# A change to a kernel

A Trainium2 kernel in raw Bass. Each change is traced through the code before it is run; then its result is given, and at the end why.

## The inputs

From the reference program:

~~~python
D_MODEL = 2048
BATCH = 1
SEQ = 256
DEPTH = 1
MIX_WIDTH = D_MODEL
DIFF_WIDTH = MIX_WIDTH // 2
MLA_WIDTH = MIX_WIDTH - DIFF_WIDTH
DH_DIFF = 64
DV_DIFF = 2 * DH_DIFF
H_DIFF = DIFF_WIDTH // DV_DIFF
QK_NOPE = 128
QK_ROPE = 64
QK_HEAD = QK_NOPE + QK_ROPE
V_MLA = 128
H_MLA = MLA_WIDTH // V_MLA
Q_LORA = 512
KV_LORA = 256
ROPE_THETA = 10000.0
D_FF = ((8 * D_MODEL + 3 * 256 - 1) // (3 * 256)) * 256
REL_BUCKETS = 32
REL_MAX_DIST = 128
Q_BLOCK = 128
EPS = 1e-6
Q_DIFF_COLS = H_DIFF * 2 * DH_DIFF
K_DIFF_COLS = H_DIFF * 2 * DH_DIFF
V_DIFF_COLS = H_DIFF * DV_DIFF
IN_COLS = Q_DIFF_COLS + K_DIFF_COLS + V_DIFF_COLS + Q_LORA + KV_LORA + QK_ROPE
MIX_WIDTH_2 = D_MODEL
GROUP_WIDTH = MIX_WIDTH_2 // 4
HEAD_DIM = 128
N_HEADS_PER_MIXER = GROUP_WIDTH // HEAD_DIM
CHUNK = 128
SHORT_CONV = 3
CONFORMER_CONV = 31
POOL_WINDOWS = (2, 4, 8, 16)
POOL_GROUP = GROUP_WIDTH // len(POOL_WINDOWS)
D_FF_2 = ((8 * D_MODEL // 3 + 255) // 256) * 256
PLE_DIM = 256
def setup_inputs(seed=0):
    out = dict(first_inputs(seed))
    for name, value in second_inputs(seed + 1).items():
        if name != "x":
            out[name + "_2"] = value
    return out
def setup_inputs(seed=0):
    import zlib
    import numpy as np
    out = dict(_drawn_inputs(seed))
    spreads = {}
    factors = {'g_norm1': 8.0,
     'g_q_diff': 8.0,
     'g_k_diff': 8.0,
     'lambda_vecs': 8.0,
     'g_subln': 24.021,
     'g_q_a': 8.0,
     'g_kv_a': 8.0,
     'g_q_mla': 8.0,
     'g_k_mla': 8.0,
     'g_norm2': 7.48,
     'sgu_ln_g_2': 49.6,
     'sgu_ln_b_2': 200.0,
     'sgu_b_2': 37.192,
     'cf_conv_b_2': 86.373,
     'cf_ln_g_2': 200.0,
     'cf_ln_b_2': 200.0,
     'norm_ple_g_2': 200.0,
     'norm_mix_g_2': 5.242,
     'pool_w_2': 3.689,
     'pool_scale_2': 8.0,
     'norm_ffn_g_2': 8.0,
     'p_2': 8.0,
     'w_ple_gate_2': 8.0,
     'w_ple_proj_2': 8.0}
    for name, (base, spread) in spreads.items():
        noise = np.random.default_rng([zlib.crc32(name.encode()), seed]).standard_normal(out[name].shape)
        drawn = base * np.exp(spread * noise) if base else spread * noise
        out[name] = __import__('jax').numpy.asarray(drawn.astype(out[name].dtype))
    for name, factor in factors.items():
        out[name] = (out[name] * factor).astype(out[name].dtype)
    return out
~~~

## The kernel

This version passes the check below. Parts that the changes do not touch are left out, as marked.

~~~python
import math
from contextlib import ExitStack
import concourse.bass as bass
import numpy as np
from concourse import mybir
F32 = mybir.dt.float32
F32R = mybir.dt.float32r
I32 = mybir.dt.int32
ALU = mybir.AluOpType
ACT = mybir.ActivationFunctionType
AX = mybir.AxisListType
P = 128
S = 256
TT = S // P
D = 2048
KT = D // P
NW = 512
PK = 2
UP = KT // PK
DFF = 5632
FFN_STEPS = DFF // NW
RAW, SPLIT = 6, 3
HEADS = 8
DH = 64
NOPE, ROPE, QK = 128, 64, 192
VW = 128
# ... lines 27 to 30 left out
QUARTERS = 4
# ... lines 32 to 38 left out
AHEAD = SPLIT
# ... lines 40 to 72 left out
FIRST, PIECES = stages()
LO_DVE = FIRST["ffn1"] + UP
LO_MIX, LO_POOL = FIRST["in2"] + 6, FIRST["ffn2"] + UP
# ... lines 76 to 87 left out
def in1_piece(p):
    if p < UP * IN1_QUARTERED:
        quarter, rest = p // (2 * IN1_QUARTERED), p % (2 * IN1_QUARTERED)
# ... lines 91 to 100 left out
LATE, LATE_TILES = 1, 4
# ... lines 102 to 106 left out
AUX = {"cols": (8, 9, 10, 11, 15, 16), "cq": 12, "ckv": 14, "mix1": 17, "gate": 25, "gate2": 29, "h2": 33, "in2": 41, "conf": 49, "pool": 52, "pool_w": 54, "su": 60, "ffn2": 66, "p": 74, "ple": 75}
OPERANDS = {"h1": 0, "cq": 8, "ckv": 10, "mix1": 11, "h2": 19}
def aux_bank(b):
    if b in AUX["cols"][:QUARTERS]:
        return 6
    return 4 + b % (3 if b < AUX["mix1"] else 4)
def aux_before(b):
    return next((k for k in range(b - 1, -1, -1) if aux_bank(k) == aux_bank(b)), None)
def build(nc, io):
    with ExitStack() as ctx:
        def sem(name):
            return ctx.enter_context(nc.semaphore(name))
# ... lines 119 to 126 left out
        fm_hi = at("fm_hi", 68, [P, KT, S], F32R)
        fm_lo = at("fm_lo", 84, [P, KT, S], F32R)
        fm_t = at("fm_t", 84, [P, KT, S])
        gate = at("gate", 100, [P, D])
# ... lines 131 to 141 left out
        gain2 = at("gain2", 110.8125, [P, KT])
        shift2 = at("shift2", 110.875, [P, KT])
# ... lines 144 to 176 left out
        bias = at("bias", 201, [P, 2, TT, S])
        turn = at("turn", 205, [P, 4, TT, ROPE // 2 * 2])
        rope_t = at("rope_t", 174, [P, 2, HEADS * ROPE // 2])
        stage = at("stage", 189, [P, 4, PK * S])
# ... lines 181 to 187 left out
        evac2 = at("evac2", 197, [P, TT, NW])
# ... lines 189 to 209 left out
        emb = at("emb", 130, [P, TT, D])
        emb_t = at("emb_t", 146, [P, 2, TT, NW])
        final_g = at("final_g", 100, [P, D])
        result = at("result", 154, [P, TT, D])
        ps = ctx.enter_context(nc.psum_tensor("ps", [P, 8, NW], F32))
        raw_landed = [sem(f"raw_landed{i}") for i in range(RAW)]
        hi_ready, lo_ready, pieces_used = sem("hi_ready"), sem("lo_ready"), sem("pieces_used")
        ada_landed = [sem(f"ada_landed{i}") for i in range(ADA)]
        ada_used, rows_ready, c_ready = sem("ada_used"), sem("rows_ready"), sem("c_ready")
        gated, h1_ready, lo_dve = sem("gated"), sem("h1_ready"), sem("lo_dve")
        unit_read, down_read = sem("unit_read"), sem("down_read")
        aux_filled, aux_drained = sem("aux_filled"), sem("aux_drained")
# ... lines 222 to 228 stand in the diff
        qkv_read, squares = sem("qkv_read"), sem("squares")
        lat_ready, qk_ready, mla_ready = sem("lat_ready"), sem("qk_ready"), sem("mla_ready")
        heads_turned, heads_copied, logits_done = sem("heads_turned"), sem("heads_copied"), sem("logits_done")
        maxes, exps_done, mix_ready = sem("maxes"), sem("exps_done"), sem("mix_ready")
        mix_turned, mix_copied, pv_done, pv_read = sem("mix_turned"), sem("mix_copied"), sem("pv_done"), sem("pv_read")
        bias_landed = [sem("bias_landed0"), sem("bias_landed1")]
        bias_used = sem("bias_used")
        tanh_done, hidden_ready, hidden_turned = sem("tanh_done"), sem("hidden_ready"), sem("hidden_turned")
        hid_hi_ready, hid_lo_ready = sem("hid_hi_ready"), sem("hid_lo_ready")
        out_landed = sem("out_landed")
        y_ready, sub_ready, sub_squared = sem("y_ready"), sem("sub_ready"), sem("sub_squared")
        pool_step, silu_step = sem("pool_step"), sem("silu_step")
        x_ready, x_cols, x_squared = sem("x_ready"), sem("x_cols"), sem("x_squared")
        block2_landed, sgu_masked, p_landed, final_landed = sem("block2_landed"), sem("sgu_masked"), sem("p_landed"), sem("final_landed")
        conf_ready, conf_padded, conf_centred = sem("conf_ready"), sem("conf_padded"), sem("conf_centred")
        sq_ready, conf_y, conf_silu = sem("sq_ready"), sem("conf_y"), sem("conf_silu")
        gelu_in, gelu_tanh, v_ready, su_ready = sem("gelu_in"), sem("gelu_tanh"), sem("v_ready"), sem("su_ready")
        short_ready, pooled_ready = sem("short_ready"), sem("pooled_ready")
        part_ready, part_hi, part_lo = sem("part_ready"), sem("part_hi"), sem("part_lo")
        tap_done, emb_tanh = sem("tap_done"), sem("emb_tanh")
        last_act, last_dve = sem("last_act"), sem("last_dve")
        block = ctx.enter_context(nc.Block())
        def sp_block2(sp, piece):
            def units(name, view, order):
                for n, u in enumerate(order):
                    for j in range(UP):
                        p = FIRST[name] + n * UP + j
                        if name == "in2" and (n, j) == (0, RAW):
                            sp.wait_ge(x_cols, 4)
                            for dst, key in ((sgu_g, "sgu_ln_g_2"), (sgu_b, "sgu_ln_b_2")):
                                sp.dma_start(dst[:, :], bass.AP(io[key].tensor, 0, [[0, P], [1, NW]])).then_inc(block2_landed, 16)
# ... lines 260 to 282 left out
        def sp_ffn(sp, piece, name, g_view, u_view, d_view, between=None):
            f = FIRST[name]
            for m in range(2 * UP):
                if m == RAW and between:
                    between()
                piece(f + m, (f + m) % RAW, (g_view, u_view)[m // UP], m % UP, 0)
            with sp.Fori(0, FFN_STEPS - 1) as i:
                for m in range(24):
                    p = i * 24 + f + 16 + m
                    slot = (f + 16 + m) % RAW
                    if m < 16:
                        piece(p, slot, (g_view, u_view)[m // UP], m % UP, i + 1)
# ... lines 295 to 307 left out
        def _(sp):
# ... lines 309 to 312 left out
            def weights(p):
# ... lines 314 to 323 left out
                else:
                    u, j = (p - FIRST["out1"]) // UP, (p - FIRST["out1"]) % UP
                    piece(p, p % RAW, io["w_out"], j, u)
            def bias_load(h):
                for t in range(TT):
                    src = bass.AP(io["rel_bias"].tensor, h * P * 2 * S + S - 1 - t * P, [[2 * S - 1, P], [1, S]])
                    sp.dma_start(bias[:, h % 2, t, :], src).then_inc(bias_landed[h % 2], 16)
# ... lines 331 to 340 left out
            sp.dma_start(gate[:, :], bass.AP(io["b_ada"].tensor, 2 * D, [[0, P], [1, D]])).then_inc(gate_landed, 16)
# ... lines 342 to 346 left out
        def act_block2(env, operand_hi, squares_x, operand_while):
            act, split, splits, split_body = env
            f, o = FIRST["in2"], FIRST["out2"]
            following = [f + AHEAD + LATE]
            def his(end):
                splits(following[0], end)
                following[0] = end
            def z_unit(n):
                u = IN2_ORDER[n]
                act.wait_ge(pieces_used, f + UP * (n + 1))
                act.wait_ge(unit_read, N_OUT1 + n)
                for t in range(TT):
                    bank = ps[:, 2 * ((N_OUT1 + n) % 2) + t, :]
                    if u == 6:
                        last = act.activation(glu[:, t, :], bank, ACT.Tanh, scale=x_half[:, t:t + 1])
                        continue
                    if u < 2:
                        act.activation(work[:, t, u * NW:(u + 1) * NW], bank, ACT.Square, scale=x_rstd[:, t:t + 1])
                    last = act.activation(z[:, t, u * NW:(u + 1) * NW], bank, ACT.Copy, scale=x_rstd[:, t:t + 1])
                last.then_inc(unit_read, 1)
            def gelu(t):
                act.wait_ge(gelu_in, t + 1)
                act.activation(work[:, t, :], work[:, t, :], ACT.Tanh, scale=GELU_C * 0.044715).then_inc(gelu_tanh, 1)
# ... lines 370 to 377 left out
            for k in range(2):
                act.wait_ge(aux_filled, AUX["conf"] + k + 1)
                act.activation(padded[:, 2 * k:2 * k + 2, 30:30 + S],
                               ps[:, aux_bank(AUX["conf"] + k), :].rearrange("p (e t) -> p e t", e=2), ACT.Copy).then_inc(conf_padded, 1)
            act.wait_ge(conf_padded, 2)
            for b in range(4):
                act.activation(conv[:, b, :], padded[:, b, 0:S], ACT.Identity, scale=col_c[:, b:b + 1],
                               bias=col_b[:, 44 + b:45 + b]).then_inc(tap_done, 1)
# ... lines 386 to 388 left out
            for k in range(2):
                act.wait_ge(aux_filled, AUX["pool"] + k + 1)
                act.activation(pooled[:, 2 * k:2 * k + 2, :].rearrange("p k t -> p (k t)"), ps[:, aux_bank(AUX["pool"] + k), :], ACT.Copy)\
# ... lines 392 to 395 left out
            for k in range(2):
                act.wait_ge(aux_filled, AUX["pool_w"] + k + 1)
                for e in range(2):
                    g = 2 * k + e
                    last = act.activation(mix_part(3)[:, g, :], ps[:, aux_bank(AUX["pool_w"] + k), e * S:(e + 1) * S], ACT.Copy,
                                          scale=col_b[:, 48 + g:49 + g])
# ... lines 402 to 413 left out
            for k in range(2):
                act.wait_ge(aux_filled, AUX["su"] + k + 1)
                act.activation(mix_part(0)[:, 2 * k:2 * k + 2, :].rearrange("p k t -> p (k t)"), ps[:, aux_bank(AUX["su"] + k), :], ACT.Copy,
                               scale=0.5).then_inc(part_hi, 1)
# ... lines 418 to 424 left out
            act.activation(mix_part(1), part[:, 0, :, :], ACT.Copy).then_inc(part_hi, 1)
            his(o + 11)
            act.wait_ge(conf_y, 1)
            for b in range(4):
                last = act.activation(part[:, 1, b, :], conv[:, b, :], ACT.Tanh, scale=col_half[:, b:b + 1], bias=col_half[:, 4 + b:5 + b])
# ... lines 430 to 432 left out
            act.activation(mix_part(2), part[:, 1, :, :], ACT.Copy, scale=0.5).then_inc(part_hi, 1)
            his(o + 2 * UP + AHEAD)
            operand_while(FIRST["out2"], UP, 4, AUX["ffn2"], col_b[:, 0:16], ahead=True)
            operand_hi(p_hi, unit_gain, 1, AUX["p"])
            act_ffn(env, "ffn2", FFN_STEPS, operand_while)
            splits(FIRST["ple_p"] + AHEAD, FIRST["ple_g"] + AHEAD)
            g = FIRST["ple_g"]
            for u in range(4):
                splits(g + UP * u + AHEAD, g + UP * (u + 1) + AHEAD)
                act.wait_ge(pieces_used, g + UP * (u + 1))
                if u >= 2:
                    act.wait_ge(x_cols, 12 + u - 1)
                for t in range(TT):
                    last = act.activation(emb_t[:, u % 2, t, :], ps[:, 2 * ((35 + u) % 2) + t, :], ACT.Tanh, scale=x_half[:, t:t + 1])
# ... lines 447 to 451 left out
            act.activation(result[:, 0, 0:1024], result[:, 0, 0:1024], ACT.Copy, scale=x_rstd[:, 0:1]).then_inc(last_act, 1)
        def act_ffn(env, name, done, operand_while):
            act, split, splits, split_body = env
            f = FIRST[name]
            def gate_tanh(j, used):
                act.wait_ge(pieces_used, used)
                if done:
                    for t in range(TT):
                        last = act.activation(silu_t[:, t, :], ps[:, t, :], ACT.Tanh, scale=x_half[:, t:t + 1])
                else:
                    last = act.activation(silu_t[:, :, :], ps[:, 0:2, :], ACT.Tanh, scale=0.5)
                last.then_inc(tanh_done, 1)
            def hidden_hi(n):
# ... lines 465 to 471 stand in the diff
            splits(f + UP + AHEAD, f + 2 * UP + AHEAD)
            with act.Fori(0, FFN_STEPS - 1) as i:
                hidden_hi(i + done + 1)
                split_body(i, f + 2 * UP + AHEAD, 24, range(8))
                gate_tanh(i, i * 24 + f + 24)
                split_body(i, f + 2 * UP + AHEAD, 24, range(8, 24))
            hidden_hi(done + FFN_STEPS)
            p = f + 16 + 24 * (FFN_STEPS - 1)
            if done:
                operand_while(p, 2, 8, AUX["ple"], col_b[:, 16:32], False)
            else:
                operand_while(p, 2, 0, AUX["in2"], col_a[:, 112:128])
        @block.scalar
        def _(act):
            def split(p, slot, hi_slot, rounds, width=NW):
                act.wait_ge(raw_landed[slot], rounds)
                if not isinstance(p, int) or p >= SPLIT:
                    act.wait_ge(pieces_used, p - SPLIT + 1)
                act.activation(w_hi[:, hi_slot, :, 0:width], raw[:, slot, :, 0:width], ACT.Copy).then_inc(hi_ready, 1)
            def splits(a, b, width=NW):
                for p in range(a, min(b, PIECES)):
                    split(p, p % RAW, p % SPLIT, 16 * (p // RAW + 1), width)
            def split_body(i, a, body, which):
# ... lines 495 to 510 stand in the diff
                cols = slice(u * NW, (u + 1) * NW)
                for t in range(TT):
                    last = act.activation(y[:, t, cols], x[:, t, cols], ACT.Square, accum_out=x_sq[:, 4 * t + u:4 * t + u + 1])
                last.then_inc(x_squared, 1)
            def operand_while(p, unit_pieces, before, bank, gain, late=True, ahead=False):
                if not ahead:
                    splits(p + AHEAD, p + 2 * unit_pieces + AHEAD)
                for u in range(4):
                    squares_x(before, u)
                    operand_hi(fm_hi, gain, 2 * u + 2, bank, 2 * u)
                    if u < 2:
                        splits(p + (2 + u) * unit_pieces + AHEAD, p + (3 + u) * unit_pieces + AHEAD)
                    if u == 2 and late:
                        splits(p + 4 * unit_pieces + AHEAD, p + 4 * unit_pieces + AHEAD + LATE)
            def scale_x(n):
                act.wait_ge(rstd_ready, n)
                for q in range(4):
                    act.activation(y[:, 0, q * NW:(q + 1) * NW], x[:, 0, q * NW:(q + 1) * NW], ACT.Copy,
                                   scale=rstd[:, 0:1]).then_inc(y_scaled, 1)
            act_ffn_env = (act, split, splits, split_body)
            act.dma_start(c_in[:, :], io["c"]).then_inc(c_landed, 16)
            act.dma_start(columns[:, :], io["cols"]).then_inc(small_landed, 16)
# ... lines 533 to 535 left out
            act.activation(c_tanh[:, :], c_in[:, :], ACT.Tanh, scale=0.5).then_inc(c_tanh_ready, 1)
# ... lines 537 to 541 left out
            for q in range(4):
                for t, done in enumerate((y_scaled, y_ready)):
                    act.activation(y[:, t, q * NW:(q + 1) * NW], x[:, t, q * NW:(q + 1) * NW], ACT.Copy,
                                   scale=rstd[:, t:t + 1]).then_inc(done, 1)
# ... lines 546 to 548 left out
            def copy_rows(group, dst):
                act.wait_ge(ada_used, ADA_FIRST[group + 1])
                act.activation(dst, ps[:, ADA_BANK, :], ACT.Copy).then_inc(rows_ready, 1)
            def h1_hi(quarter):
                for k in (2 * quarter, 2 * quarter + 1):
                    act.wait_ge(h1_ready, k + 1)
                    act.activation(fm_hi[:, 2 * k:2 * k + 2, :], fm_t[:, 2 * k:2 * k + 2, :], ACT.Copy).then_inc(stage_hi, 1)
            part_splits(0, AHEAD)
            act.wait_ge(lam_ready, 2)
            act.activation(lam[:, 0:2], lam[:, 2:4], ACT.Exp).then_inc(lam_exp, 1)
            for g in range(QUARTERS):
                copy_rows(g, mod_rows[:, g, :])
                h1_hi(g)
                part_splits(6 * g + AHEAD, 6 * g + 6 + AHEAD)
            part_splits(24 + AHEAD, 32 + AHEAD)
            operand_hi(cq_hi, col_b[:, 64:68], 2, AUX["cq"])
            operand_hi(ckv_hi, col_b[:, 68:70], 1, AUX["ckv"])
            part_splits(32 + AHEAD, 48 + AHEAD)
            copy_rows(G_SHIFT2, mod_rows[:, 0, :])
            act.wait_ge(unit_read, 6)
            for t in range(TT):
                act.activation(y[:, t, :], qkv[:, t, 0:2048], ACT.Square).then_inc(squares, 1)
            part_splits(48 + AHEAD, 64 + AHEAD)
            act.wait_ge(unit_read, 8)
            following = 64 + AHEAD
            for u in range(7):
                r = 8 + u
                end = FIRST["q_b"] + 2 * u + 2 if u < 3 else FIRST["kv_b"] + u - 2
                splits(following, min(74, end + AHEAD))
                following = min(74, end + AHEAD)
                act.wait_ge(pieces_used, end)
                dst, n = (q_mla, u) if u < 3 else (kv_mla, u - 3)
                for t in range(TT):
                    last = act.activation(dst[:, t, :, :].rearrange("p h d -> p (h d)")[:, n * NW:(n + 1) * NW],
                                          ps[:, 2 * (r % 2) + t, :], ACT.Copy)
                last.then_inc(unit_read, 1)
                if u == 2:
                    copy_rows(G_SHIFT2 + 1, mod_rows[:, 1, :])
                if u == 3:
                    act.wait_ge(unit_read, 11)
# ... lines 589 to 591 left out
            def copy_heads(n):
# ... lines 593 to 599 left out
                for a in range(2):
                    last = act.activation(qk_t[:, n % 2, a, :], ps[:, 4, a * S:(a + 1) * S], ACT.Copy, scale=gains[a])
                if n >= HEADS and n % 2 == 0:
                    last = act.activation(pe_t[:, n // 2 % 2, :, :].rearrange("p a t -> p (a t)"), ps[:, 1, :], ACT.Copy)
                last.then_inc(heads_copied, 1)
            def exps(n):
# ... lines 606 to 609 left out
                for c in range(comps):
                    for t in range(TT):
                        k = 2 * c + t
                        if n < HEADS:
                            src, scale = probs[:, n % 2, c, t, :], 1.0
                        else:
                            src, scale = ps[:, 2 * (n % 2), t * S:(t + 1) * S], QK ** -0.5
                        last = act.activation(probs[:, n % 2, c, t, :], src, ACT.Exp, bias=row_max[:, n % 2, k:k + 1],
                                              scale=scale, accum_out=row_sum[:, n % 2, k:k + 1])
                last.then_inc(exps_done, 1)
            def copy_mix(n):
# ... lines 621 to 623 left out
                act.activation(mixed_t[:, n % 2, :, :].rearrange("p k t -> p (k t)"), ps[:, 6, :], ACT.Copy).then_inc(mix_copied, 1)
            copy_heads(0)
            act.wait_ge(unit_read, 15)
# ... lines 627 to 630 left out
            for s in range(2 * HEADS + 1):
# ... lines 632 to 639 left out
                if s == 2:
                    splits(FIRST["out1"], FIRST["out1"] + AHEAD)
                if s == 2 * HEADS:
                    copy_rows(G_GATE + 1, gate2_rows[:, :])
                if 3 <= s < HEADS + 3:
                    n = s - 3
                    act.wait_ge(pv_read, n + 1)
                    for t in range(TT):
                        last = act.activation(qkv[:, t, n * VW:(n + 1) * VW], y[:, t, n * VW:(n + 1) * VW], ACT.Square,
                                              accum_out=ssq[:, 48 + 8 * t + n:49 + 8 * t + n])
                    last.then_inc(sub_squared, 1)
            operand_hi(fm_hi, gsub, 8, AUX["mix1"])
            splits(74 + AHEAD, 82 + AHEAD)
# ... lines 653 to 667 stand in the diff
            rests(FIRST["in2"] + AHEAD, LO_MIX)
            pool.wait_ge(block2_landed, 5 * 16)
            pool.affine_select(out=sgu_rows[:, :, :], in_=sgu_rows[:, :, :], compare_op=ALU.is_ge, fill=0.0, base=0,
                               pattern=[[0, 4], [-1, P]], channel_multiplier=1).then_inc(sgu_masked, 1)
            pool.wait_ge(part_hi, 5)
            pool.wait_ge(part_lo, 2)
            pool.tensor_tensor(mix_lo[:, 4:8, :], part[:, 0, :, :], mix_hi[:, 4:8, :], ALU.subtract).then_inc(part_lo, 1)
            pool_ffn(rests, rest_loop, "ffn2", LO_POOL - FIRST["ffn2"])
            rests(FIRST["ple_p"] + AHEAD, PIECES)
        def pool_ffn(rests, rest_loop, name, first):
            f = FIRST[name]
            rests(f + first, f + 16 + AHEAD)
            rest_loop(f + 16 + AHEAD, FFN_STEPS - 1, 24)
            p = f + 16 + 24 * (FFN_STEPS - 1)
            rests(p + AHEAD, p + UP + AHEAD)
        @block.gpsimd
        def _(pool):
            def rest(p, slot, hi_slot, width=NW):
                pool.wait_ge(hi_ready, p + 1)
                pool.tensor_tensor(w_lo[:, slot, :, 0:width], raw[:, slot, :, 0:width], w_hi[:, hi_slot, :, 0:width],
                                   ALU.subtract).then_inc(lo_ready, 1)
            def rests(a, b, width=NW):
                for p in range(a, min(b, PIECES)):
                    rest(p, p % RAW, p % SPLIT, width)
            def rest_loop(a, n, body):
                with pool.Fori(0, n) as i:
                    for m in range(body):
                        p = a + m
                        rest(i * body + p, p % RAW, p % SPLIT)
# ... lines 697 to 710 left out
            pool_ffn(rests, rest_loop, "ffn1", LO_DVE - FIRST["ffn1"])
            pool_block2(pool, rests, rest_loop)
        def dve_block2(env):
# ... lines 714 to 721 left out
            def low_taps(p, end, n):
                for k in range(p, end):
                    lows(f + k + 1)
                    tap(n + k - p)
            def drained(banks):
                for _ in range(banks):
# ... lines 728 to 732 left out
            dve.wait_ge(unit_read, N_OUT1 + 2)
# ... lines 734 to 756 left out
            dve.wait_ge(unit_read, N_OUT1 + 5)
# ... lines 758 to 798 left out
            dve.wait_ge(aux_drained, env["counts"]["aux"])
# ... lines 800 to 802 left out
            dve.wait_ge(unit_read, N_OUT1 + 7)
# ... lines 804 to 843 left out
            dve.wait_ge(aux_drained, env["counts"]["aux"])
# ... lines 845 to 868 left out
            for u in range(4):
# ... lines 870 to 874 left out
                last.then_inc(unit_read, 1)
                dve.wait_ge(unit_read, 28 + u)
# ... lines 877 to 892 left out
            for u in range(4):
                e = emb_t[:, u % 2, :, :]
                cols = slice(u * NW, (u + 1) * NW)
                dve.wait_ge(emb_tanh, u + 1)
                dve.tensor_scalar(e, e, 1.0, 0.5, ALU.add, ALU.mult).then_inc(unit_read, 1)
                dve.wait_ge(unit_read, N_OUT2 + 4 + u + 1)
                link(dve.tensor_tensor(e, e, emb[:, :, cols], ALU.mult))
                dve.tensor_tensor(x[:, :, cols], x[:, :, cols], e, ALU.add).then_inc(x_cols, 1)
                dve.wait_ge(x_cols, 12 + u + 1)
                last = dve.tensor_tensor(result[:, :, cols], x[:, :, cols], final_g[:, cols].unsqueeze(1).to_broadcast([P, TT, NW]),
# ... lines 903 to 908 left out
        def dve_ffn(env, name, done, next_gain):
            dve, link = env["dve"], env["link"]
            f = FIRST[name]
            def silu(j, up_end, first):
# ... lines 913 to 918 left out
                if done:
# ... lines 920 to 928 left out
            def add_down(m, d, end, bank=4):
                dve.wait_ge(pieces_used, end)
                cols = slice(d * NW, (d + 1) * NW)
                if not done:
                    for t in range(TT):
                        product = ps[:, bank + 2 * (d % 2) + t, :]
                        last = dve.tensor_tensor(product, product, gate2[:, cols], ALU.mult)
# ... lines 936 to 938 left out
                for t in range(TT):
                    last = dve.tensor_tensor(x[:, t, cols], ps[:, bank + 2 * (d % 2) + t, :], x[:, t, cols], ALU.add)
                last.then_inc(down_read, 1)
            silu(done, f + 16, done == 0)
            hidden_lo(done + 1)
            with dve.Fori(0, FFN_STEPS - 1) as i:
                silu(i + done + 1, i * 24 + f + 32, False)
                for d in range(4):
                    add_down(i * 4 + 4 * done + d, d, i * 24 + f + 34 + 2 * d)
                hidden_lo(i + done + 2)
            f += 16 + 24 * (FFN_STEPS - 1)
            for d in range(4):
                m = 4 * (done + FFN_STEPS - 1) + d
# ... lines 952 to 954 left out
                if d:
                    env["operand_lo"](fm_hi, fm_lo, next_gain, 2 * d, 2 * d - 2)
            env["operand_lo"](fm_hi, fm_lo, next_gain, 8, 6)
        @block.vector
        def _(dve):
            counts = {"step": 0, "aux": 0, "stage": OPERANDS["cq"], "low": LO_MIX}
            def link(ins):
                counts["step"] += 1
                ins.then_inc(step, 1)
                dve.wait_ge(step, counts["step"])
            def aux():
                b = counts["aux"]
                counts["aux"] += 1
                dve.wait_ge(aux_filled, b + 1)
                return ps[:, aux_bank(b), :]
            def rsqrt(dst, src, tmp):
                link(dve.tensor_scalar(dst.bitcast(I32), src.bitcast(I32), 1, None, ALU.arith_shift_right))
                link(dve.tensor_scalar(dst.bitcast(I32), dst.bitcast(I32), -1, 0x5F3759DF, ALU.mult, ALU.add))
                for _ in range(3):
                    link(dve.tensor_tensor(tmp, dst, dst, ALU.mult))
                    link(dve.scalar_tensor_tensor(tmp, tmp, -0.5, src, ALU.mult, ALU.mult))
                    link(dve.scalar_tensor_tensor(dst, tmp, 1.5, dst, ALU.add, ALU.mult))
# ... lines 977 to 991 left out
                rsqrt(x_rstd, ssq[:, 0:2], rtmp[:, 0:2])
                dve.tensor_scalar(x_half, x_rstd, 0.5, None, ALU.mult)
                link(dve.scalar_tensor_tensor(x_gate, x_rstd, 0.5, x_rstd, ALU.mult, ALU.mult))
                dve.sem_inc(rstd_ready, 1)
            def operand_lo(hi, lo, gain, banks, start=0):
                for k in range(start, banks):
                    bank = aux()
                    counts["stage"] += 1
                    dve.wait_ge(stage_hi, counts["stage"])
                    for kt in (2 * k, 2 * k + 1):
                        last = dve.scalar_tensor_tensor(lo[:, kt, :], bank[:, kt % 2 * S:(kt % 2 + 1) * S], gain[:, kt:kt + 1],
                                                        hi[:, kt, :], ALU.mult, ALU.subtract)
# ... lines 1004 to 1020 stand in the diff
                slot, width = p % RAW, in1_width(p) if p < FIRST["q_b"] else NW
                dve.wait_ge(hi_ready, p + 1)
                dve.tensor_tensor(w_lo[:, slot, :, 0:width], raw[:, slot, :, 0:width], w_hi[:, p % SPLIT, :, 0:width],
                                  ALU.subtract).then_inc(lo_dve, 1)
            def modulation(half, shift, shift_bias, gain, scale_bias, norm_gain):
                bank = aux().rearrange("p (b q r) -> p q b r", b=4, q=4)
                cols = slice(8 * half, 8 * half + 8)
                def column(tile):
                    return tile[:, cols].rearrange("p (q b) -> p q b", q=2)
                dve.tensor_tensor(column(shift), bank[:, 0:2, :, 0], column(shift_bias), ALU.add)
                link(dve.tensor_tensor(column(gain), bank[:, 2:4, :, 0], column(scale_bias), ALU.add))
                dve.sem_inc(aux_drained, 1)
                link(dve.scalar_tensor_tensor(gain[:, cols], gain[:, cols], 1.0, norm_gain[:, cols], ALU.add, ALU.mult))
            def lows(end):
                for p in range(counts["low"], end):
                    rest(p)
                counts["low"] = max(counts["low"], end)
            def modulation1(quarter):
                bank = aux().rearrange("p (b q r) -> p q b r", b=4, q=4)
                cols = slice(4 * quarter, 4 * quarter + 4)
                dve.tensor_tensor(shift1[:, cols], bank[:, 0, :, 0], col_a[:, 32 + 4 * quarter:36 + 4 * quarter], ALU.add)
                link(dve.tensor_tensor(gain1[:, cols], bank[:, 1, :, 0], col_a[:, 48 + 4 * quarter:52 + 4 * quarter], ALU.add))
                dve.tensor_tensor(shift1[:, cols], bank[:, 2, :, 0], shift1[:, cols], ALU.add)
                link(dve.tensor_tensor(gain1[:, cols], bank[:, 3, :, 0], gain1[:, cols], ALU.add))
                dve.sem_inc(aux_drained, 1)
                link(dve.scalar_tensor_tensor(gain1[:, cols], gain1[:, cols], 1.0, col_a[:, 16 + 4 * quarter:20 + 4 * quarter],
                                              ALU.add, ALU.mult))
            def h1_scale(k):
                for kt in (2 * k, 2 * k + 1):
                    last = dve.tensor_scalar(fm_t[:, kt, :], fm_t[:, kt, :], gain1[:, kt:kt + 1], shift1[:, kt:kt + 1], ALU.mult, ALU.add)
                last.then_inc(h1_ready, 1)
            def h1_lo(k):
                dve.wait_ge(stage_hi, k + 1)
                dve.tensor_tensor(fm_lo[:, 2 * k:2 * k + 2, :], fm_t[:, 2 * k:2 * k + 2, :], fm_hi[:, 2 * k:2 * k + 2, :],
                                  ALU.subtract).then_inc(stage_lo, 1)
# ... lines 1056 to 1060 left out
            def copy_unit(r, end, dst, width=NW, scale=None, bank=None):
                dve.wait_ge(pieces_used, end)
                for t in range(TT):
                    src = ps[:, (2 * (r % 2) if bank is None else bank) + t, 0:width]
                    if scale is None:
                        last = dve.tensor_copy(dst(t), src)
                    else:
                        last = dve.tensor_scalar(dst(t), src, scale[:, t:t + 1], None, ALU.mult)
                last.then_inc(unit_read, 1)
            env = dict(dve=dve, link=link, aux=aux, rsqrt=rsqrt, mean_to_rstd=mean_to_rstd, x_norm=x_norm,
                       operand_lo=operand_lo, lows=lows, copy_unit=copy_unit, counts=counts)
# ... lines 1072 to 1102 left out
            def latents():
                for t in range(TT):
                    link(dve.scalar_tensor_tensor(evac2[:, t, :], lat[:, t, 0:NW], 1.0 / 512, lat[:, t, 0:NW],
                                                  ALU.mult, ALU.mult, accum_out=ssq[:, t:t + 1]))
                    link(dve.scalar_tensor_tensor(evac2[:, t, 0:256], lat[:, t, NW:768], 1.0 / 256, lat[:, t, NW:768],
# ... lines 1108 to 1119 left out
            def in1_evacuate(r):
                if r == 0:
                    copy_unit(0, in1_end(0), lambda t: lat[:, t, 0:NW], bank=IN1_BANKS[0])
                elif r == 1:
                    copy_unit(1, in1_end(1), lambda t: lat[:, t, NW:832], LAT_TAIL, bank=IN1_BANKS[1])
                    dve.wait_ge(unit_read, 2)
# ... lines 1126 to 1131 left out
            for p in range(FIRST["out1"]):
# ... lines 1133 to 1141 left out
                if p == 53:
                    dve.wait_ge(unit_read, 6)
# ... lines 1144 to 1198 left out
            def logits(n):
                q = n % 2
                dve.wait_ge(logits_done, n + 1)
                if n < HEADS:
                    dve.wait_ge(bias_landed[q], 32 * (n // 2 + 1))
                    ins = dve.scalar_tensor_tensor(probs[:, q, :, :, :].rearrange("p c t k -> p c (t k)"), ps[:, 2 * q:2 * q + 2, :],
                                                   DH ** -0.5,
                                                   bias[:, q, :, :].rearrange("p t k -> p (t k)").unsqueeze(1).to_broadcast([P, 2, TT * S]),
# ... lines 1207 to 1233 left out
            def read_pv(n):
                dve.wait_ge(pv_done, n + 1)
                src = ps[:, 5, 0:TT * VW].rearrange("p (t d) -> p t d", t=TT)
                if n < HEADS:
                    last = dve.tensor_copy(y[:, :, n * VW:(n + 1) * VW], src)
                else:
                    for t in range(TT):
                        last = dve.tensor_scalar(y[:, t, n * VW:(n + 1) * VW], src[:, t, :], row_inv[:, n % 2, t:t + 1], None, ALU.mult)
                last.then_inc(pv_read, 1)
            for s in range(2 * HEADS + 2):
# ... lines 1244 to 1249 left out
                if s == 3:
                    for p in range(FIRST["out1"], FIRST["out1"] + AHEAD):
                        rest(p)
# ... lines 1253 to 1258 left out
                    scale_latent(s - 3)
                if s in (4, 5):
                    rope_queries(s - 4)
                if s == 12:
                    dve.wait_ge(sub_squared, HEADS)
                    link(dve.tensor_scalar(ssq[:, 0:16], ssq[:, 48:64], 1.0 / VW, EPS, ALU.mult, ALU.add))
                    rsqrt(rstd[:, 0:16], ssq[:, 0:16], rtmp[:, 0:16])
                if s in (13, 14):
                    t = s - 13
                    v = y[:, t, 0:1024].rearrange("p (h d) -> p h d", d=VW)
                    dve.tensor_tensor(v, v, spread(8 * t, VW), ALU.mult).then_inc(sub_ready, 1)
            operand_lo(fm_hi, fm_lo, gsub, 8)
# ... lines 1271 to 1277 stand in the diff
                    row = (gate, gate2)[u]
                    dve.wait_ge(gate_landed, 32)
                    for q in range(4):
                        bank = aux()
                        dve.tensor_tensor(row[:, q * NW:(q + 1) * NW], bank, row[:, q * NW:(q + 1) * NW], ALU.add)\
# ... lines 1283 to 1304 stand in the diff
            pe, fill, turn_tiles, turn_y, product, unit = (env[k] for k in ("pe", "fill", "turn_tiles", "turn_y", "product", "unit"))
            f = FIRST["in2"]
            def z_unit(n, part=None):
                if n == 0:
                    pe.wait_ge(down_read, LEAD + 4 * FFN_STEPS)
                    b = 2 * (N_OUT1 % 2)
                    banks = (ps[:, b, :], ps[:, b + 1, :])
                    product(fm_hi, fm_lo, KT, f, banks, operand_after=27, part=range(LATE_TILES))
                    env["turn_x"](0, 3)
                    product(fm_hi, fm_lo, KT, f, banks, operand_after=27, part=range(LATE_TILES, KT))
                    return
                unit(N_OUT1 + n, fm_hi, fm_lo, KT, f + UP * n, part=part)
            def token_tiles(tile):
                return lambda kt, t: tile[:, t, kt * P:(kt + 1) * P]
# ... lines 1319 to 1335 left out
            pe.wait_ge(unit_read, N_OUT1 + 3)
# ... lines 1337 to 1377 left out
            pe.wait_ge(unit_read, N_OUT1 + 8)
# ... lines 1379 to 1393 left out
            pe_ffn(env, "ffn2", FFN_STEPS, N_OUT2, AUX["ple"], 35)
            for u in range(4):
                unit(N_OUT2 + u, p_hi, p_lo, 2, FIRST["ple_p"] + u, operand_after=43 if u == 0 else None)
            for u in range(4):
                unit(N_OUT2 + 4 + u, fm_hi, fm_lo, KT, FIRST["ple_g"] + UP * u, operand_after=44 if u == 0 else None)
        def pe_ffn(env, name, done, units, aux_before, operand_after):
            pe, product = env["pe"], env["product"]
            f = FIRST[name]
            def gate_up(j, p, like, first):
                banks = (ps[:, 0, :], ps[:, 1, :])
                if first:
                    early = range(LATE_TILES if done else 6)
                    pe.wait_ge(unit_read, units)
                    product(fm_hi, fm_lo, KT, p, banks, NW, like, operand_after, part=early)
                    if done:
                        env["turn_x"](4, 3)
                        pe.wait_ge(p_landed, 16)
                        env["turn_tiles"](1, lambda kt, t: p_rows[:, t, kt * P:(kt + 1) * P])
                    else:
                        env["turn_y"](2, 4, 8)
                    product(fm_hi, fm_lo, KT, p, banks, NW, like, operand_after, part=range(early.stop, KT))
# ... lines 1415 to 1441 left out
            pe.wait_ge(down_read, LEAD + 4 * (done + FFN_STEPS - 1))
            pe.wait_ge(hid_lo_ready, done + FFN_STEPS)
# ... lines 1444 to 1449 left out
        def _(pe):
            counts = {"aux": 0}
# ... lines 1452 to 1465 left out
            def turn_y(n, start=0, banks=8):
                def src(kt, t):
                    if t == 0 and kt % 4 == 0:
                        pe.wait_ge(y_scaled, 4 * (n - 1) + kt // 4 + 1)
                        pe.wait_ge(y_ready, 4 * (n - 1) + kt // 4 + 1)
                    return y[:, t, kt * P:(kt + 1) * P]
                turn_tiles(banks, src, start)
            def product(hi, lo, kts, p, banks, width=NW, like=None, operand_after=None, mixers=False, part=None):
                like = p if like is None else like
                for kt in part or range(kts):
                    piece = like + kt // PK
                    tile = MIX_TILES[kt] if mixers else kt
                    if mixers and kt % 4 == 0:
                        pe.wait_ge(part_lo, kt // 4 + 1)
                    if kt % PK == 0:
                        if operand_after is not None:
                            pe.wait_ge(stage_lo, operand_after + kt // 2 + 1)
                        by_dve, count = low_count(piece)
                        pe.wait_ge(lo_dve if by_dve else lo_ready, p + (kt // PK + count - piece))
# ... lines 1485 to 1491 left out
            def unit(r, hi, lo, kts, p, width=NW, operand_after=None, mixers=False, part=None):
                if r >= 2 and (part is None or part.start == 0):
                    pe.wait_ge(unit_read, r - 1)
                product(hi, lo, kts, p, (ps[:, 2 * (r % 2), :], ps[:, 2 * (r % 2) + 1, :]), width, None, operand_after, mixers, part)
            def ada(n):
# ... lines 1497 to 1503 left out
                for q in range(4):
                    kt = 2 * m + q // 2 if group < QUARTERS else m
# ... lines 1506 to 1548 left out
            for p in range(6 * QUARTERS, FIRST["q_b"]):
                r, j = in1_piece(p)
                if j == 0:
                    pe.wait_ge(unit_read, r - 1)
# ... lines 1553 to 1557 left out
                if p == in1_end(3) - 1:
                    pe.wait_ge(lat_ready, 1)
                    pe.wait_ge(unit_read, 3)
# ... lines 1561 to 1575 left out
            def turn_heads(n):
                if n == 0:
                    pe.wait_ge(aux_drained, counts["aux"])
# ... lines 1579 to 1584 left out
                for a in range(2):
                    for t in range(TT):
                        if n < HEADS:
                            src = qkv[:, t, a * 1024 + n * P:a * 1024 + (n + 1) * P]
                        else:
                            src = (q_mla, kv_mla)[a][:, t, n - HEADS, 0:NOPE]
                        last = pe.transpose(ps[:, 4, a * S + t * P:a * S + (t + 1) * P], src, ident[:, :])
                if n >= HEADS and n % 2 == 0:
                    h = n - HEADS
                    for a in range(2):
                        for t in range(TT):
                            src = (q_pe, k_pe)[a][:, t, h:h + 2, :].rearrange("p h d -> p (h d)")
                            last = pe.transpose(ps[:, 1, a * S + t * P:a * S + (t + 1) * P], src, ident[:, :])
                last.then_inc(heads_turned, 1)
            def head_logits(n):
# ... lines 1600 to 1603 left out
                elif n == 0:
                    pe.wait_ge(unit_read, 15)
# ... lines 1606 to 1618 left out
            def turn_mix(n):
# ... lines 1620 to 1625 left out
                for k in range(2):
                    for t in range(TT):
                        src = mixed[:, n % 2, t, k * P:(k + 1) * P] if n < HEADS else probs[:, n % 2, 0, t, k * P:(k + 1) * P]
# ... lines 1629 to 1674 left out
    for first, end, part in ADA_GROUPS:
# ... lines 1676 to 1708 left out
def kernel(**inputs):
# ... lines 1710 to 1719 left out
    for name, a in laid_out(given).items():
        a = _np.ascontiguousarray(a)
        arrays[f"in_{name}"] = a
        io[name] = nc.dram_tensor(f"in_{name}", a.shape, F32, kind="ExternalInput").ap()
    io["out"] = nc.dram_tensor("out_0", (1, S, D), F32, kind="ExternalOutput").ap()
# ... lines 1725 to 1727 left out
~~~

## The check

Each version is built for the chip and then run in the instruction-level simulator with its race detector on. The run must end, and the outputs must be finite and agree with the reference within bounds. A version can fail by a data race, a semaphore race, a deadlock, NaN or inf, wrong values, a read of memory that it has not written, or a refusal by the build. The simulator fills memory that was never written with NaN and refuses most reads of bytes that still belong to an earlier tile.

## Change 1, to the kernel above

~~~diff
--- before.py
+++ after.py
@@ -222,7 +222,7 @@
         stage_hi, stage_lo = sem("stage_hi"), sem("stage_lo")
         small_landed, x_landed, consts_ready = sem("small_landed"), sem("x_landed"), sem("consts_ready")
         gate_landed = sem("gate_landed")
-        step = sem("step")
+        step, h2_scaled = sem("step"), sem("h2_scaled")
         sumsq_act, rstd_ready, y_scaled = sem("sumsq_act"), sem("rstd_ready"), sem("y_scaled")
         c_landed, c_tanh_ready = sem("c_landed"), sem("c_tanh_ready")
         lam_ready, lam_exp = sem("lam_ready"), sem("lam_exp")
@@ -465,7 +465,7 @@
                 act.wait_ge(hidden_turned, n)
                 act.activation(hid_hi[:, :, :].rearrange("p k t -> p (k t)"), ps[:, 2:4, :].rearrange("p b t -> p (b t)"), ACT.Copy)\
                    .then_inc(hid_hi_ready, 1)
-            splits(f + AHEAD + 1, f + UP + AHEAD)
+            splits(f + AHEAD + (LATE if done else 4), f + UP + AHEAD)
             if done:
                 act.wait_ge(rstd_ready, 4)
             gate_tanh(0, f + 8)
@@ -495,16 +495,12 @@
                 for m in which:
                     p = a + m
                     split(i * body + p, p % RAW, p % SPLIT, i * (16 * (body // RAW)) + 16 * (p // RAW + 1))
-            def operand_hi(dst, gain, banks, first_bank, start=0, shift=None):
+            def operand_hi(dst, gain, banks, first_bank, start=0):
                 for k in range(start, banks):
                     act.wait_ge(aux_filled, first_bank + k + 1)
                     bank = ps[:, aux_bank(first_bank + k), :]
                     for kt in (2 * k, 2 * k + 1):
-                        src, scale = bank[:, kt % 2 * S:(kt % 2 + 1) * S], gain[:, kt:kt + 1]
-                        if shift is None:
-                            last = act.activation(dst[:, kt, :], src, ACT.Copy, scale=scale)
-                        else:
-                            last = act.activation(dst[:, kt, :], src, ACT.Identity, scale=scale, bias=shift[:, kt:kt + 1])
+                        last = act.activation(dst[:, kt, :], bank[:, kt % 2 * S:(kt % 2 + 1) * S], ACT.Copy, scale=gain[:, kt:kt + 1])
                     last.then_inc(stage_hi, 1)
             def squares_x(before, u):
                 act.wait_ge(x_cols, before + u + 1)
@@ -653,15 +649,18 @@
             for u in range(4):
                 if u < 3:
                     splits(82 + 8 * u + AHEAD, 90 + 8 * u + AHEAD)
-                act.wait_ge(x_ready, u + 1)
                 cols = slice(u * NW, (u + 1) * NW)
                 for t in range(TT):
+                    act.wait_ge(x_ready, TT * u + t + 1)
                     last = act.activation(y[:, t, cols], x[:, t, cols], ACT.Square, accum_out=x_sq[:, 4 * t + u:4 * t + u + 1])
                 last.then_inc(sumsq_act, 1)
             scale_x(2)
-            operand_hi(fm_hi, gain2, 4, AUX["h2"], shift=shift2)
-            splits(FIRST["ffn1"] + AHEAD, FIRST["ffn1"] + AHEAD + 1)
-            operand_hi(fm_hi, gain2, 8, AUX["h2"], 4, shift2)
+            for k in range(UP):
+                if k >= 4:
+                    splits(FIRST["ffn1"] + k - 1, FIRST["ffn1"] + k)
+                act.wait_ge(h2_scaled, k + 1)
+                act.activation(fm_hi[:, 2 * k:2 * k + 2, :].rearrange("p k t -> p (k t)"), stage[:, k % 4, :], ACT.Copy)\
+                   .then_inc(stage_hi, 1)
             act_ffn(act_ffn_env, "ffn1", 0, operand_while)
             act_block2(act_ffn_env, operand_hi, squares_x, operand_while)
         def pool_block2(pool, rests, rest_loop):
@@ -1004,17 +1003,19 @@
                     last.then_inc(stage_lo, 1)
                     dve.wait_ge(stage_lo, counts["stage"])
                     dve.sem_inc(aux_drained, 1)
-            def h2_lo(k):
+            def h2_scale(k):
                 bank = aux()
-                counts["stage"] += 1
-                dve.wait_ge(stage_hi, counts["stage"])
                 if k >= 4:
-                    dve.wait_ge(stage_lo, counts["stage"] - 4)
+                    dve.wait_ge(stage_lo, OPERANDS["h2"] + k - 3)
                 for kt in (2 * k, 2 * k + 1):
                     last = dve.tensor_scalar(stage[:, k % 4, kt % 2 * S:(kt % 2 + 1) * S], bank[:, kt % 2 * S:(kt % 2 + 1) * S],
                                              gain2[:, kt:kt + 1], shift2[:, kt:kt + 1], ALU.mult, ALU.add)
-                link(last)
+                last.then_inc(h2_scaled, 1)
+                dve.wait_ge(h2_scaled, k + 1)
                 dve.sem_inc(aux_drained, 1)
+            def h2_lo(k):
+                counts["stage"] += 1
+                dve.wait_ge(stage_hi, counts["stage"])
                 dve.tensor_tensor(fm_lo[:, 2 * k:2 * k + 2, :].rearrange("p k t -> p (k t)"), stage[:, k % 4, :],
                                   fm_hi[:, 2 * k:2 * k + 2, :].rearrange("p k t -> p (k t)"), ALU.subtract).then_inc(stage_lo, 1)
             def rest(p):
@@ -1271,7 +1272,7 @@
             following = FIRST["out1"] + AHEAD
             for u in range(4):
                 end = FIRST["out1"] + UP * (u + 1)
-                for p in range(following, min(end + AHEAD, FIRST["ffn1"])):
+                for p in range(following, min(end + AHEAD, FIRST["ffn1"] + AHEAD - 1)):
                     rest(p)
                 following = end + AHEAD
                 if u < 2:
@@ -1283,22 +1284,27 @@
                            .then_inc(aux_drained, 1)
                     dve.wait_ge(aux_drained, counts["aux"])
                 dve.wait_ge(pieces_used, end)
-                for t in range(TT):
-                    last = dve.tensor_tensor(evac2[:, t, :], ps[:, 2 * ((15 + u) % 2) + t, :], gate[:, u * NW:(u + 1) * NW], ALU.mult)
-                last.then_inc(unit_read, 1)
-                dve.wait_ge(unit_read, 16 + u)
-                for t in range(TT):
-                    last = dve.tensor_tensor(x[:, t, u * NW:(u + 1) * NW], x[:, t, u * NW:(u + 1) * NW], evac2[:, t, :], ALU.add)
-                last.then_inc(x_ready, 1)
-                dve.wait_ge(x_ready, u + 1)
+                cols = slice(u * NW, (u + 1) * NW)
+                for t in range(TT):
+                    gated_out = dve.tensor_tensor(evac2[:, t, :], ps[:, 2 * ((15 + u) % 2) + t, :], gate[:, cols], ALU.mult)
+                    if t == TT - 1:
+                        gated_out.then_inc(unit_read, 1)
+                        dve.wait_ge(unit_read, 16 + u)
+                    else:
+                        link(gated_out)
+                    dve.tensor_tensor(x[:, t, cols], x[:, t, cols], evac2[:, t, :], ALU.add).then_inc(x_ready, 1)
+                dve.wait_ge(x_ready, TT * (u + 1))
             norm_x()
-            for k in range(3):
-                rest(FIRST["ffn1"] + k)
-            for k in range(3):
+            h2_scale(0)
+            h2_scale(1)
+            h2_lo(0)
+            rest(FIRST["ffn1"] + 2)
+            h2_lo(1)
+            for k in range(2, UP):
+                h2_scale(k)
+                if k >= 3:
+                    rest(FIRST["ffn1"] + k)
                 h2_lo(k)
-            for k in range(3, UP):
-                h2_lo(k)
-                rest(FIRST["ffn1"] + k)
             dve_ffn(env, "ffn1", 0, col_a[:, 112:128])
             dve_block2(env)
         def pe_block2(env, counts):
~~~

### Trace

1. Hunks in order.
- `h2_scaled` is a new semaphore.
- `act_ffn`: the first `splits` starts at f+7 for ffn1 and f+4 for ffn2.
- `operand_hi` loses `shift`.
- ACT: `x_ready` waits go per t. The two shifted `operand_hi` calls become eight copies from `stage` to `fm_hi`, with splits interleaved from k=4.
- DVE: `h2_lo` is divided into `h2_scale` (PSUM to `stage`) and `h2_lo` (`stage` minus `fm_hi`).
- The `rest` bound in out1 rises from ffn1 to ffn1+2.
- out1 evacuation works per t on `evac2`, `x`, `x_ready`.
- The h2 sequence is reordered.

2. Numbers. The call `splits(74 + AHEAD, 82 + AHEAD)`, followed by `82 + 8 * u + AHEAD`, gives out1 = 74..105 and f = 106. `OPERANDS["h2"]` is 19. The h2 aux banks are 33..40, in PSUM banks 5,6,7,4,5,6,7,4.

3. Are all pieces split exactly once? The u=2 trip ends with `splits(101, 109)`, so hi reaches 108 = f+2. The k loop gives k=4: f+3, k=5: f+4, k=6: f+5, k=7: f+6. `act_ffn` resumes at f+AHEAD+4 = f+7. There is no gap. For ffn2, LATE=1 keeps f+4.

4. Are all low parts made once and in order? The u=3 trip runs `range(101, min(109, 108))`, giving 101..107 = up to f+1. Then come `rest(FIRST["ffn1"] + 2)` and k=3..7 for f+3..f+7. Pool starts at `LO_DVE` = f+8. `lo_dve` therefore still rises in piece order.

5. Can rests of 106 and 107 block before unit 3 is evacuated? They need `hi_ready` 107 and 108. ACT's splits of them wait for `pieces_used` 104 and 105. PE reaches those inside unit r=18, which waits `unit_read` >= 17, posted at u=1. The low parts 101..105 precede 106 in DVE's own loop. ACT enters `splits(101, 109)` after squaring u=1, whose `x_ready` 3 and 4 are already posted. Split 108 needs 106 used, but DVE does not wait for it here. On the printed lines this drains. The SP and PE lines for out1 are left out.

6. Is `w_lo` slot 107%6=5 free? It held 101; `hi_ready` 108 implies `pieces_used` >= 105. The w_hi slot 107%3 held 104, also used by then. That closes the overwrite.

7. out1 evacuation. t=0: the multiply into `evac2[:,0]` is followed by `link(gated_out)`, then the add. t=1: the multiply increments `unit_read`, then `dve.wait_ge(unit_read, 16 + u)`. Since t=0 was already waited on, releasing both banks is sound. Before the next u overwrites `evac2`, `dve.wait_ge(x_ready, TT * (u + 1))` covers both adds. The Trainium skill's VectorE page warns that a same-engine read after write needs a semaphore; each such pair here has one.

8. `x_ready` values: DVE posts 1..8, and ACT waits 2u+t+1, from 1 at (0,0) to 8 at (3,1). ACT's square reads x[:,t,cols] after that very add, while DVE may write the other t. These are disjoint bytes. No printed line elsewhere waits on `x_ready`.

9. h2, k=0,1. `h2_scale(0)` waits `aux_filled` 34, writes `stage` slot 0, increments `h2_scaled` to 1 and waits on it, then raises `aux_drained`. Does ACT still read that PSUM bank? No: its source is now `stage[:, k % 4, :]`, so the drain after DVE's own read suffices. ACT copies on `h2_scaled` 1 and posts `stage_hi` 20; `h2_lo(0)` waits for 20. `rest(f+2)` needs `hi_ready` 109, already on ACT's path without DVE. `h2_lo(1)` waits 21.

10. Could k=3 deadlock? After `h2_scale(3)`, `rest(f+3)` needs ACT's k=4 split, behind ACT's k=3 copy (`h2_scaled` 4, posted). That split waits `pieces_used` f+1. PE needs `stage_lo` 20 and `lo_dve` for f, both done, and `unit_read` from u=3. It closes.

11. k=4. PE runs `early = range(6)`, pieces f..f+2, needing `stage_lo` 22 from `h2_lo(2)`: posted. Then `turn_y(2, 4, 8)` fills aux 37..40, reusing banks of 33..36, all drained by scales 0..3. It needs `y_scaled` from `scale_x(2)` and `y_ready` from the normalising step, both before the h2 loops. `h2_scale(4)` gets its bank. `rest(f+4)` needs ACT's k=5 split, after copy 4 (`h2_scaled` 5, posted), and `pieces_used` f+2. No cycle.

12. k=6: `rest(f+6)` needs ACT's k=7 split with `pieces_used` f+4. Piece f+3 needs all of `turn_y`, `stage_lo` 23 and `lo_dve` for f+3, given by trip 3. k=7: `rest(f+7)` needs the split in `act_ffn` after copy 7 (`h2_scaled` 8, posted) and `pieces_used` f+5; piece f+4 needs `stage_lo` 24 and its low part from trip 4. Both close.

13. `stage` reuse: scale(4) rewrites slot 0. It waits `stage_lo` >= 19+4-3 = 20, posted by `h2_lo(0)`, which itself waited for ACT's read through `stage_hi` 20. For k=7: 23, from lo(3). ACT's new read is thus ordered too.

14. Does `fm_hi` lose protection, now that ACT has no `aux_filled` wait there? Its old readers are out1's matmuls. DVE waited `pieces_used` 106 before u=3 and only later posts `h2_scaled`, so the order carries across.

15. Legality and values: the ACT copy is fp32 SBUF to fp32r SBUF, [P,512] both sides, and the low part is the exact remainder of the same `stage` value. The old path scaled separately on two engines; the new one is at least as consistent. `stage` spans 189..197 KiB, adjacent to `evac2`, with no new extent. The remaining printed `operand_hi` calls pass no `shift`.

16. Weighing. Every new wait traced has a producer ahead of it. The riskiest access is ACT's read of `stage` against the rewrite at k+4, closed by `dve.wait_ge(stage_lo, OPERANDS["h2"] + k - 3)` behind `h2_lo`'s `stage_hi` wait. What stays open is any left-out use of `x_ready`, or an SP or PE wait near piece 106. The forecast is a pass.

Verdict before the run: it passes the check (chance of passing: 90 in 100).

### Result

The version passed the check. It also gave the right result on a Trainium2 chip.

## Why change 1 passed

A near version deadlocked:

~~~text
DeadlockException: Deadlock detected!
simulate(): machine quiescent with 21 timeline(s) still parked — deadlock:
  core 0 I-1786: parked on SemWait { wait: SyncWait { sync_type: semaphore, id: 130, ant_name: Some("h2_scaled"), wait_mode: sem_ge_imm, wait_value: Some(6), wait_reg: None }, receive_overhead_ns: 8 }
  core 0 I-3036: parked on SemWait { wait: SyncWait { sync_type: semaphore, id: 106, ant_name: Some("hi_ready"), wait_mode: sem_ge_imm, wait_value: Some(115), wait_reg: None }, receive_overhead_ns: 35 }
[cut]
~~~

From that version to this one:

~~~diff
--- before.py
+++ after.py
@@ -466,5 +466,5 @@
                 act.activation(hid_hi[:, :, :].rearrange("p k t -> p (k t)"), ps[:, 2:4, :].rearrange("p b t -> p (b t)"), ACT.Copy)\
                    .then_inc(hid_hi_ready, 1)
-            splits(f + AHEAD + 1, f + UP + AHEAD)
+            splits(f + AHEAD + (LATE if done else 4), f + UP + AHEAD)
             if done:
                 act.wait_ge(rstd_ready, 4)
@@ -657,6 +657,6 @@
             scale_x(2)
             for k in range(UP):
-                if k == 4:
-                    splits(FIRST["ffn1"] + AHEAD, FIRST["ffn1"] + AHEAD + 1)
+                if k >= 4:
+                    splits(FIRST["ffn1"] + k - 1, FIRST["ffn1"] + k)
                 act.wait_ge(h2_scaled, k + 1)
                 act.activation(fm_hi[:, 2 * k:2 * k + 2, :].rearrange("p k t -> p (k t)"), stage[:, k % 4, :], ACT.Copy)\
~~~

The tight place is the new loop between ACT and DVE. ACT's copies now wait for `h2_scaled`, which DVE posts, and DVE's `rest(FIRST["ffn1"] + k)` waits for `hi_ready`, which ACT posts. With f = 106, trip k of DVE needs the split of piece f+k before it can reach `h2_scale(k + 1)`. `splits(FIRST["ffn1"] + k - 1, FIRST["ffn1"] + k)`, from k = 4, supplies it: after copy 3 comes piece 109, after copy 4 piece 110, up to 112 after copy 6. `act_ffn` resumes at 113 after copy 7.

The near version split only 109 there and left 110 onward to `act_ffn`, behind all eight copies. DVE posts `h2_scaled` 5, then stops in `rest` of 110 at `hi_ready` 111. ACT's k = 5 copy waits for `h2_scaled` 6, as I-1786 reports. I-3036, at `hi_ready` 115, is likely Pool's first ffn1 piece, 114; DVE's own wait is likely in the cut part.

The rule comes from the code: both queues run in program order, so neither wait can be met. Before the change ACT's `operand_hi` read PSUM on `aux_filled` and did not wait directly on a post from DVE's scaling.

The trace in hindsight. The forecast was right. Steps 10 to 12 decided it: they pair `rest(f+k)`, for k = 3, 4, 6 and 7, with the ACT split behind copy k, and the near run confirms that this pairing is what matters. Step 3 had already counted the splits without gap or repeat.

Recounted: splits of 109, 110, 112 and 113 wait for `pieces_used` 107, 108, 110 and 111, and the `stage` rewrite waits run from 20 to 23.

Step 16 names the `stage` rewrite as riskiest; the near run shows the split order was at least as fragile. Steps 5 and 11 rested partly on left-out SP, PE and `norm_x` lines. The pass settles step 16's doubts on `x_ready` and the waits near piece 106 for the simulator; the chip run gave the right result.

To carry over. When one engine's step starts to wait on another engine that itself waits for the first one's pieces, pair each wait with its post trip by trip in both queues' program order, and check that every needed post stands before the next wait on the other engine.
